# A change to a kernel

A Trainium2 kernel in raw Bass. Each change is traced through the code before it is run; then its result is given, and at the end why.

## The inputs

From the reference program:

~~~python
D_MODEL = 1024
BATCH = 1
SEQ = 256
DEPTH = 2
GRID_W = 64
HEAD_DIM = 64
EPS = 1e-6
ROPE_THETA = 10000.0
Q_BLOCK = 128
NEG_INF = -1e30
NA_HEADS = 4
NA_WIN_ROWS = 8
NA_WIN_COLS = 16
GQA_Q_HEADS = 6
GQA_KV_HEADS = 2
DIL_GROUPS = ((128, 1), (512, 4), (2048, 16))
DIL_HEADS_PER_GROUP = 2
DIL_HEADS = len(DIL_GROUPS) * DIL_HEADS_PER_GROUP
QA_W = NA_HEADS * HEAD_DIM
QB_W = GQA_Q_HEADS * HEAD_DIM
QC_W = DIL_HEADS * HEAD_DIM
KA_W = NA_HEADS * HEAD_DIM
KB_W = GQA_KV_HEADS * HEAD_DIM
KC_W = DIL_HEADS * HEAD_DIM
Q_W = QA_W + QB_W + QC_W
KV_W = KA_W + KB_W + KC_W
N_BRANCHES = 3
GATE_W = N_BRANCHES * D_MODEL
IN_W = Q_W + 2 * KV_W + GATE_W
BR_A = NA_HEADS * HEAD_DIM
BR_B = GQA_Q_HEADS * HEAD_DIM
BR_C = DIL_HEADS_PER_GROUP * HEAD_DIM
BRANCH_W = BR_A + BR_B + BR_C
FFN_DIM = 2816
N_EXPERTS = 8
TOP_K = 2
EXPERT_DIM = 3584
kernel_name = 'hybrid_gated_mixer_encoder'
_drawn_inputs = setup_inputs
def setup_inputs(seed: int = 0) -> dict:
    key = jax.random.key(seed)
    ks = jax.random.split(key, 12)
    n_dense = (DEPTH + 1) // 2
    n_moe = DEPTH // 2
    f32 = jnp.float32
    nrm = jax.random.normal
    x = nrm(ks[0], (BATCH, SEQ, D_MODEL), f32)
    norm_gains = 1.0 + 0.1 * nrm(ks[1], (DEPTH, 2, D_MODEL), f32)
    w_in = nrm(ks[2], (DEPTH, D_MODEL, IN_W), f32) * D_MODEL ** -0.5
    qk_gains = 1.0 + 0.1 * nrm(ks[3], (DEPTH, 3, 2, HEAD_DIM), f32)
    na_rpb = 0.1 * nrm(ks[4], (DEPTH, NA_HEADS, 2 * NA_WIN_ROWS - 1, 2 * NA_WIN_COLS - 1), f32)
    branch_scale = jnp.concatenate([
        jnp.full((BR_A,), BR_A ** -0.5, f32),
        jnp.full((BR_B,), BR_B ** -0.5, f32),
        jnp.full((BR_C,), BR_C ** -0.5, f32)])
    w_branch = nrm(ks[5], (DEPTH, BRANCH_W, D_MODEL), f32) * branch_scale[None, :, None]
    w_out = nrm(ks[6], (DEPTH, D_MODEL, D_MODEL), f32) * D_MODEL ** -0.5
    ffn_w_gu = nrm(ks[7], (n_dense, D_MODEL, 2 * FFN_DIM), f32) * D_MODEL ** -0.5
    ffn_w_down = nrm(ks[8], (n_dense, FFN_DIM, D_MODEL), f32) * FFN_DIM ** -0.5
    moe_router = nrm(ks[9], (n_moe, D_MODEL, N_EXPERTS), f32) * D_MODEL ** -0.5
    moe_w_gu = nrm(ks[10], (n_moe, N_EXPERTS, D_MODEL, 2 * EXPERT_DIM), f32) * D_MODEL ** -0.5
    moe_w_down = nrm(ks[11], (n_moe, N_EXPERTS, EXPERT_DIM, D_MODEL), f32) * EXPERT_DIM ** -0.5
    return {'x': x, 'norm_gains': norm_gains, 'w_in': w_in, 'qk_gains': qk_gains,
            'na_rpb': na_rpb, 'w_branch': w_branch, 'w_out': w_out,
            'ffn_w_gu': ffn_w_gu, 'ffn_w_down': ffn_w_down, 'moe_router': moe_router,
            'moe_w_gu': moe_w_gu, 'moe_w_down': moe_w_down}
def setup_inputs(seed=0):
    import zlib
    import numpy as np
    out = dict(_drawn_inputs(seed))
    spreads = {}
    factors = {}
    for name, (base, spread) in spreads.items():
        noise = np.random.default_rng([zlib.crc32(name.encode()), seed]).standard_normal(out[name].shape)
        drawn = base * np.exp(spread * noise) if base else spread * noise
        out[name] = __import__('jax').numpy.asarray(drawn.astype(out[name].dtype))
    for name, factor in factors.items():
        out[name] = (out[name] * factor).astype(out[name].dtype)
    return out
~~~

## The kernel

This version passes the check below. Parts that the changes do not touch are left out, as marked.

~~~python
from contextlib import ExitStack
import numpy as np
import concourse.bass as bass
from concourse import mybir
F32 = mybir.dt.float32
F32R = mybir.dt.float32r
I32 = mybir.dt.int32
ALU = mybir.AluOpType
ACT = mybir.ActivationFunctionType
AX_X = mybir.AxisListType.X
P = 128
SEQ, D_MODEL, DEPTH = 256, 1024, 2
BLOCKS = SEQ // P
DC = D_MODEL // P
HEAD = 64
GRID_W = 64
GRID_ROWS = SEQ // GRID_W
EPS = 1e-6
SCALE = HEAD ** -0.5
# ... lines 20 to 36 left out
FFN = 2816
EXPERTS, EXPERT_DIM = 8, 3584
SLOTS = 128
ROUNDS = -(-SEQ // SLOTS)
TILE = 2048
COLS = 512
# ... lines 43 to 46 left out
FFN_COLS = 256
# ... lines 48 to 59 left out
C_IOTA8 = C_IOTA + SLOTS
C_BAND = C_IOTA8 + EXPERTS
C_MOD4 = C_BAND + BLOCKS * SEQ
C_MOD16 = C_MOD4 + 4
C_COLM = C_MOD16 + 16
C_ROPE = C_COLM + GRID_W
# ... lines 66 to 71 stand in the diff
    for c in range(DIL_PER_GROUP):
        tiles = [((NA_HEADS + GQA_Q) // 2 + g, Q_HEADS // 2 + (NA_HEADS + GQA_KV) // 2 + g, c)
# ... lines 74 to 101 left out
    for layer in range(DEPTH):
# ... lines 103 to 124 left out
MOE = moe_tiles()
ND = len(DENSE)
PLACE = {t: n for n, t in enumerate(DENSE)}
WIDTH = [OC * 256 if kind == "branch" else TILE for kind, _, _ in DENSE] + [TILE] * len(MOE)
MOE_PLACE = {t: j for j, t in enumerate(MOE)}
def build(nc, x_in, norm_gains, w_in, qk_gains, na_rpb, w_branch, w_out, ffn_w_gu, ffn_w_down,
# ... lines 131 to 141 left out
    with ExitStack() as ctx:
        def sb(name, cols, dt=F32, scope=ctx):
            return scope.enter_context(nc.sbuf_tensor(name, [P, cols], dt))
        def sb_split(name, cols):
            with ExitStack() as scope:
                raw = sb(name, cols, F32, scope)
            return raw, sb(name + "_lo", cols, F32R)
        def sem(name):
            return ctx.enter_context(nc.semaphore(name))
# ... lines 151 to 158 stand in the diff
        qk_gain = sb("qk_gain", 6 * HEAD)
        gain_rows = sb("gain_rows", P)
        gainT = sb("gainT", 2 * DEPTH * DC)
        router_sb = sb("router_sb", DC * EXPERTS)
        router_hi, router_lo = sb("router_hi", DC * EXPERTS, F32R), sb("router_lo", DC * EXPERTS, F32R)
        neg_half = sb("neg_half", BLOCKS * QK_HEADS)
        sumsq = sb("sumsq", 2 * BLOCKS)
        rstd = sb("rstd", BLOCKS)
        head_ss = sb("head_ss", BLOCKS * QK_HEADS)
        head_rstd = sb("head_rstd", BLOCKS * QK_HEADS)
        neg_max = sb("neg_max", NU * BLOCKS)
        exp_sum = sb("exp_sum", NU * BLOCKS)
        exp_rsum = sb("exp_rsum", NU * BLOCKS)
        route = sb("route", 11 * BLOCKS * EXPERTS)
        pick = sb("pick", 9 * BLOCKS)
# ... lines 174 to 180 stand in the diff
            qkT_area = sb("qkT_area", QK_HEADS // 2 * SEQ, F32, early)
            bias_sb = sb("bias_sb", BLOCKS * NA_HEADS * SEQ, F32, early)
            probT_area = sb("probT_area", 6 * SEQ, F32, early)
            rope_tab = sb("rope_tab", 4 * 2 * BLOCKS * HEAD, F32, early)
            gate_area = sb("gate_area", 3 * DC * SEQ, F32, early)
            score_area = sb("score_area", BLOCKS * 3 * SEQ, F32, early)
# ... lines 187 to 193 stand in the diff
        hi_slot = [w_hi[:, s * TILE:(s + 1) * TILE] for s in range(HI_RING)]
        v_sb = v_area[:, :].rearrange("p (b n) -> p b n", b=BLOCKS)
# ... lines 196 to 201 left out
        hT = [pair(a_hi, a_lo, DC * SEQ, SEQ), pair(b_hi, b_lo, DC * SEQ, SEQ)]
        oT = pair(b_hi, b_lo, OC * SEQ, SEQ)
# ... lines 204 to 210 stand in the diff
        square = [score_area[:, i * COLS:(i + 1) * COLS] for i in range(2)]
        gate_y = [a[:, 0:2 * SEQ].rearrange("p (b t) -> p b t", b=2) for a in (score_area, prob_area)]
# ... lines 213 to 245 left out
        slot_weight = cut(1)
        logitsT = weigh.rearrange("p b t -> p (b t)")[0:EXPERTS, :]
        def route_tile(i):
            return route[:, i * BLOCKS * EXPERTS:(i + 1) * BLOCKS * EXPERTS].rearrange("p (b e) -> p b e", b=BLOCKS)
        lg, eq, cand, is_first, lg2, is_second, sel, gate, rank, gate_t, rank_t = [route_tile(i) for i in range(11)]
        rank_x, gate_x = [v.rearrange("p b e -> p (b e)").rearrange("p (e b) -> p e b", b=BLOCKS) for v in (rank_t, gate_t)]
        two = 2 * BLOCKS
        row_of = rows_f[:, 0:two * EXPERTS].rearrange("p (k b e) -> p k b e", k=2, b=BLOCKS)
        row_at = rows_f[:, two * EXPERTS:(two + BLOCKS) * EXPERTS].rearrange("p (b e) -> p b e", b=BLOCKS)
        row_f = rows_f[:, (two + BLOCKS) * EXPERTS:]
        def pick_tile(i):
            return pick[:, i * BLOCKS:(i + 1) * BLOCKS]
        x_loaded, ident_loaded, gains_loaded, cst_loaded = [sem(f"x_block{b}_loaded") for b in range(BLOCKS)], sem("ident_loaded"), sem("gains_loaded"), sem("cst_loaded")
        router_loaded, router_hi_ready, router_ready = sem("router_loaded"), sem("router_hi_ready"), sem("router_ready")
        logitsT_done, logitsT_ready = sem("logitsT_done"), sem("logitsT_ready")
# ... lines 261 to 286 left out
        choose_ready, weigh_ready, picked_done, picked_ready = (
# ... lines 288 to 293 stand in the diff
        placeT_done, placeT_ready = sem("placeT_done"), sem("placeT_ready")
        silu_done, act_ready, actT_done, actT_ready = sem("silu_done"), sem("act_ready"), sem("actT_done"), sem("actT_ready")
        y_hi_ready, y_ready, scattered = sem("y_hi_ready"), sem("y_ready"), sem("scattered")
        dve_step = sem("dve_step")
# ... lines 298 to 307 left out
            return bank[g] if s == 0 else bank[4 + 2 * (s % 2) + g]
# ... lines 309 to 314 stand in the diff
            act.wait_ge(*landed)
            if free is not None:
                act.wait_ge(w_used, free)
            nc.scalar.copy(hi_slot[n % HI_RING][:, 0:WIDTH[n]], raw[:, 0:WIDTH[n]]).then_inc(hi_ready, 1)
        def split_lo(eng, n, slot, hi_count, begun=False):
            eng.wait_ge(hi_ready, hi_count)
            cols = slice(WIDTH[n] // 2 if begun else 0, WIDTH[n])
            raw, hi, lo = [v[:, cols] for v in (raw_slot[slot], hi_slot[n % HI_RING], lo_slot[slot])]
            eng.tensor_tensor(lo, raw, hi, ALU.subtract).then_inc(lo_ready, 1)
# ... lines 324 to 356 left out
        def passes(eng, first_picks, body, next_round=None):
            def one_round(first_item):
                first = isinstance(first_item, int)
# ... lines 360 to 373 left out
        def _(sp):
            def source(kind, layer, n):
                def rows(w):
                    return w.rearrange("(c p) n -> p c n", p=P)
                if kind == "qkv":
                    col = n // 2 * COLS
# ... lines 380 to 388 left out
                col = n * FFN_COLS + (FFN if kind == "u" else 0)
                return rows(ffn_w_gu[layer])[:, :, col:col + FFN_COLS]
            for b in range(BLOCKS):
                sp.dma_start(x[:, b, :], x_in[b * P:(b + 1) * P, :]).then_inc(x_loaded[b], 16)
            sp.dma_start(cst[:, C_IDENT:C_TRI], constants[:, C_IDENT:C_TRI]).then_inc(ident_loaded, 16)
            sp.dma_start(gain_rows[0:2 * DEPTH * DC, :], norm_gains.rearrange("l k (c p) -> (l k c) p", p=P))\
                .then_inc(gains_loaded, 16)
            for n, tile in enumerate(DENSE):
                if n == 2:
# ... lines 398 to 400 left out
                    sp.dma_start(attn_cst[:, :], constants[:, C_BAND:C_ZERO]).then_inc(cst_loaded, 16)
                    sp.dma_start(cst[:, C_TRI:], constants[:, C_TRI:C_BAND]).then_inc(cst_loaded, 16)
                    sp.dma_start(router, moe_router[0].rearrange("(c p) e -> p c e", p=P)).then_inc(router_loaded, 16)
                src = source(*tile)
                dst = raw_slot[n % DENSE_RING][:, 0:int(np.prod(src.shape[1:]))]
                if n >= DENSE_RING:
                    sp.wait_ge(w_used, n - DENSE_RING + 1)
                sp.dma_start(dst.rearrange("p (c n) -> p c n", c=src.shape[1]), src)\
                    .then_inc(slot_landed[n % DENSE_RING], 16)
            def load_tile(j, e):
                kind, f, half = MOE[j]
# ... lines 412 to 414 left out
                else:
                    col = f * COLS + (EXPERT_DIM if kind == "u" else 0)
                    w = moe_w_gu[0, e].rearrange("(c p) n -> p c n", p=P)
                    src = w[:, 4 * half:4 * half + 4, col:col + COLS]
                slot = moe_slot(j)
                sp.dma_start(raw_slot[slot].rearrange("p (c n) -> p c n", c=src.shape[1]), src)\
                    .then_inc(slot_landed[slot], 16)
            def load_first(before, e):
                for j in range(MOE_RING):
# ... lines 424 to 433 stand in the diff
                    load_tile(j, e)
                    if pick_next and j == MOE_TILES // 2:
                        load_picked(item, e)
            def load_round(first_item):
# ... lines 438 to 443 stand in the diff
                if slot < DENSE_RING:
                    sp.wait_ge(w_used, ND - DENSE_RING + dense_order.index(slot) + 1)
                elif slot < DENSE_RING + attn_slots:
                    sp.wait_ge(oT_ready, DEPTH * NU)
                else:
                    sp.wait_ge(merged_ready, DEPTH * DC)
                load_tile(j, 0)
            load_round(0)
            if OVER:
                sp.wait_ge(most_ready, 1)
# ... lines 454 to 458 left out
            sp.wait_ge(x_final, 1)
            sp.dma_start(out.rearrange("(b p) n -> p b n", p=P), x).then_inc(stored, 16)
            sp.wait_ge(stored, 16)
        @block.gpsimd
        def _(pool):
            steps = [0]
            def own(ins):
                steps[0] += 1
                ins.then_inc(pool_step, 1)
                pool.wait_ge(pool_step, steps[0])
# ... lines 469 to 482 left out
            def norm_power(k):
                for b in range(BLOCKS):
                    first, second = [sumsq[:, 2 * b + half:2 * b + half + 1] for half in range(2)]
                    pool.wait_ge(sumsq_done, 2 * BLOCKS * k + 2 * b + 2)
                    own(nc.gpsimd.tensor_scalar(first, first, second, EPS, ALU.add, ALU.add))
                    nc.gpsimd.tensor_tensor(rstd[:, b:b + 1], first, neg_half[:, 0:1], ALU.pow).then_inc(rstd_ready, 1)
            def head_power(layer, n):
# ... lines 490 to 493 left out
                half = neg_half[:, 0:BLOCKS * (hi - lo)].rearrange("p (b h) -> p b h", b=BLOCKS)
                nc.gpsimd.tensor_tensor(hr[:, :, lo:hi], v, half, ALU.pow).then_inc(head_rstd_ready, 1)
# ... lines 496 to 518 left out
            def bias_mask(layer):
                pool.wait_ge(bias_loaded, 16 * BLOCKS * 2 * NA_HEADS * (layer + 1))
                v = bias_sb[:, :].rearrange("p (n c) -> p n c", c=GRID_W)
                nc.gpsimd.tensor_tensor(v, v, colmask.unsqueeze(1).broadcast_to([P, v.shape[1], GRID_W]),
                                        ALU.add).then_inc(bias_ready, 1)
            for layer in range(DEPTH):
                first = PLACE[("qkv", layer, 0)]
# ... lines 526 to 542 left out
            for b in range(BLOCKS):
                nc.gpsimd.tensor_tensor(h[:, b, :], h[:, b, :], gain_row, ALU.mult).then_inc(h_scaled, 1)
# ... lines 545 to 548 left out
            own(nc.gpsimd.tensor_tensor(row_at, row_at, ranks, ALU.add))
            own(nc.gpsimd.tensor_scalar(rank, ranks, float(SLOTS), 2.0 * NO_ROW, ALU.is_ge, ALU.mult))
            own(nc.gpsimd.tensor_tensor(row_at, row_at, rank, ALU.add))
            for k, onehot in enumerate((is_first, is_second)):
                own(nc.gpsimd.tensor_tensor(row_of[:, k], row_at, onehot, ALU.mult))
            for n in (EXPERTS // 2, EXPERTS // 4, 1):
                v = row_of.rearrange("p k b e -> p (k b) e")
# ... lines 556 to 561 stand in the diff
                for b in range(BLOCKS):
# ... lines 563 to 568 stand in the diff
            split = Splitter(act, "hi")
            def norm_squares(k):
                for b in range(BLOCKS):
                    if k == 0:
                        act.wait_ge(x_loaded[b], 16)
                    for half in range(2):
                        if k:
                            act.wait_ge(x_ready, 4 * (k - 1) + 2 * b + half + 1)
                            act.wait_ge(rstd_ready, BLOCKS * k)
                        cols = slice(half * 512, (half + 1) * 512)
                        nc.scalar.activation(h[:, b, cols], x[:, b, cols], ACT.Square, scale=D_MODEL ** -0.5,
                                             accum_out=sumsq[:, 2 * b + half:2 * b + half + 1]).then_inc(sumsq_done, 1)
            def hT_hi(k):
                for c in range(DC):
# ... lines 583 to 588 left out
                    nc.scalar.activation(hT[k % 2][0][:, c, :], bank[4 + c % 4][:, c // 4 * SEQ:(c // 4 + 1) * SEQ],
                                         ACT.Copy, scale=gains[:, k, c:c + 1]).then_inc(hT_hi_ready, 1)
            def qkv_out(layer):
                for i in range(QKV_TILES):
# ... lines 593 to 606 left out
                    if 0 < width < COLS:
                        nc.scalar.copy(qk_sb[:, b, n * COLS:QK_W], bank[i % 4][:, 0:width])
                        nc.scalar.copy(v_sb[:, b, 0:COLS - width], bank[i % 4][:, width:]).then_inc(qkv_copied, 1)
                    elif width:
                        nc.scalar.copy(qk_sb[:, b, n * COLS:(n + 1) * COLS], bank[i % 4][:, :]).then_inc(qkv_copied, 1)
# ... lines 612 to 620 left out
            def exponents(layer, u):
# ... lines 622 to 624 left out
                for b in range(BLOCKS):
                    if kind == "B":
                        s = next(i for i, t in enumerate(SCORE_TILES) if t == (u, 0))
                        src, scale = bank[s % 3][:, b * SEQ:(b + 1) * SEQ], SCALE
                    else:
                        src, scale = score_area[:, b * n:(b + 1) * n], 1.0
# ... lines 631 to 642 left out
            def oT_hi_part(layer, u):
                rows, chunk = o_place(u)
                act.wait_ge(pv_done, NU * layer + u + 1)
                nc.scalar.copy(oT[0][rows, chunk, :], bank[3][rows, 0:SEQ]).then_inc(oT_hi_ready, 1)
# ... lines 647 to 649 left out
            def merged_hi_part(layer, m):
                act.wait_ge(merged_sum, DC * layer + m + 1)
                nc.scalar.copy(mergedT[0][:, m, :], gate_sum[m % 2]).then_inc(merged_hi_ready, 1)
            for layer in range(DEPTH):
# ... lines 654 to 701 left out
                if layer % 2 == 0:
                    for s in range(FFN_STEPS):
                        gate_tile = used(layer // 2, "g", s)
                        split.dense(gate_tile + 2)
                        if layer == 0 and 2 <= s < 6:
                            n = EXPERTS // 4
                            act.dma_start(
# ... lines 709 to 714 stand in the diff
                        nc.scalar.activation(ffn_act[s % 2], ffn_bank(s, 0)[:, :], ACT.Silu)\
                            .then_inc(ffn_silu_done, 1)
# ... lines 717 to 720 left out
            def picked_hi_part(item):
                for g in range(2):
                    act.wait_ge(picked_done, item * 2 + (g + 1))
                    nc.scalar.copy(pickedT[0][:, 4 * g:4 * g + 4, :].rearrange("p c t -> p (c t)"),
                                   bank[4 + g][:, :]).then_inc(picked_hi, 1)
# ... lines 726 to 728 left out
            def expert(item, e, more, first):
                def act_hi_part(f):
# ... lines 731 to 733 left out
                    nc.scalar.copy(actT[0][:, f % 2].rearrange("p j t -> p (j t)"), bank[6][:, :]).then_inc(act_hi, 1)
# ... lines 735 to 744 left out
                act_hi_part(FBLOCKS - 1)
                split.moe(item, MOE_TILES)
# ... lines 747 to 756 stand in the diff
            passes(act, first_picks, expert)
        @block.vector
        def _(dve):
            steps = [0]
            def own(ins):
                steps[0] += 1
                ins.then_inc(dve_step, 1)
                dve.wait_ge(dve_step, steps[0])
# ... lines 765 to 782 left out
            def head_sums(layer, i):
# ... lines 784 to 786 left out
                nc.vector.tensor_reduce(ss[:, b, 8 * n:8 * n + heads],
                                        square[i % 2][:, 0:heads * HEAD].rearrange("p (h d) -> p h d", d=HEAD),
                                        AX_X, ALU.add).then_inc(ss_done, 1)
# ... lines 790 to 827 left out
            def masked_scores(layer, u):
                tiles, _, _, kind = UNITS[u]
                n = len(tiles) * SEQ
                if kind != "B":
# ... lines 832 to 853 left out
                    dve.wait_ge(score_masked, len(MASKED_TILES) * layer + MASKED_TILES.index(s) + 1)
                    nc.vector.tensor_reduce(nmax[:, u, :], score_area[:, 0:BLOCKS * n].rearrange("p (b k) -> p b k", b=BLOCKS),
                                            AX_X, ALU.max, negate=True).then_inc(max_ready, 1)
                else:
# ... lines 858 to 861 left out
                    nc.vector.tensor_scalar(nmax[:, u, :], nmax[:, u, :], SCALE, None, ALU.mult).then_inc(max_ready, 1)
# ... lines 863 to 870 left out
            def oT_lo_part(layer, u):
                rows, chunk = o_place(u)
                dve.wait_ge(oT_hi_ready, NU * layer + u + 1)
                nc.vector.tensor_tensor(oT[1][rows, chunk, :], bank[3][rows, 0:SEQ], oT[0][rows, chunk, :],
                                        ALU.subtract).then_inc(oT_ready, 1)
            def merge(layer, m):
# ... lines 877 to 887 left out
                nc.vector.tensor_tensor(gate_yc[s], c[:, 0:SEQ], gatesT[:, 2 * DC + m, :], ALU.mult).then_inc(y_read, 1)
                dve.wait_ge(y_read, k + 1)
                own(nc.vector.tensor_tensor(gate_yab[s], gate_y[s][:, 0, :], gate_y[s][:, 1, :], ALU.add))
                nc.vector.tensor_tensor(gate_sum[s], gate_yab[s], gate_yc[s], ALU.add).then_inc(merged_sum, 1)
# ... lines 892 to 895 left out
            def split_router():
# ... lines 897 to 899 left out
                nc.vector.tensor_tensor(router_lo[:, :], router_sb[:, :], router_hi[:, :], ALU.subtract).then_inc(router_ready, 1)
            def add_residual(k, last_tile):
                for i in range(4):
# ... lines 903 to 907 left out
                    nc.vector.tensor_tensor(v, v, bank[i][:, :], ALU.add).then_inc(x_ready, 1)
            split = Splitter(dve, "lo")
            for layer in range(DEPTH):
                first = PLACE[("qkv", layer, 0)]
# ... lines 912 to 951 left out
                if layer % 2 == 0:
                    for s in range(FFN_STEPS):
# ... lines 954 to 964 left out
                        nc.vector.tensor_tensor(lo, ffn_act[s % 2], hi, ALU.subtract).then_inc(ffn_act_ready, 1)
# ... lines 966 to 968 left out
            v0, i0, v1, i1, gap, ex, den, w0, w1 = [pick_tile(i) for i in range(9)]
# ... lines 970 to 980 left out
            nc.vector.tensor_copy(logitsT, bank[0][0:EXPERTS, 0:SEQ]).then_inc(logitsT_ready, 1)
# ... lines 982 to 986 left out
            nc.vector.tensor_tensor(gap, v1, v0, ALU.subtract).then_inc(gap_ready, 1)
            nc.vector.tensor_tensor(sel, is_first, is_second, ALU.add).then_inc(sel_ready, 1)
# ... lines 989 to 995 left out
            nc.vector.tensor_copy(gate_x, gate.rearrange("p b e -> p e b")).then_inc(banks_read, 4)
# ... lines 997 to 999 left out
            nc.vector.tensor_scalar(rank_x, rank.rearrange("p b e -> p e b"), -1000.0, None, ALU.add).then_inc(ranks_ready, 1)
            dve.wait_ge(ranks_ready, 1)
            nc.vector.tensor_reduce(most[:, 0:1], bank[1][:, BLOCKS * EXPERTS:(BLOCKS + 1) * EXPERTS],
                                    AX_X, ALU.max).then_inc(most_ready, 1)
            def over_slots(v):
                return v.unsqueeze(2).broadcast_to([P, BLOCKS, SLOTS])
            def choose_tokens(item, e):
# ... lines 1007 to 1013 stand in the diff
                dve.wait_ge(picked_hi, item * 2 + (g + 1))
                nc.vector.tensor_tensor(lo, bank[4 + g][:, :], hi, ALU.subtract).then_inc(picked_ready, 1)
            def first_picks(item):
                choose_tokens(item, 0)
                split.moe(item, 1)
# ... lines 1019 to 1025 stand in the diff
                    up_tile = MOE_PLACE[("u", f, 1)]
                    split.moe(item, up_tile + 1 + 2)
                    dve.wait_ge(silu_done, item * FBLOCKS + f + 1)
                    dve.wait_ge(w_used, moe_used(item, up_tile))
                    nc.vector.tensor_tensor(moe_act[f % 2], moe_act[f % 2], bank[3][:, :], ALU.mult).then_inc(act_ready, 1)
                def act_split(f):
                    if f < FBLOCKS - 1:
                        split.moe(item, MOE_PLACE[("g", f + 1, 1)] + 1 + 2)
                    hi, lo = [v[:, f % 2].rearrange("p j t -> p (j t)") for v in actT]
                    dve.wait_ge(act_hi, item * FBLOCKS + f + 1)
# ... lines 1036 to 1074 stand in the diff
            passes(dve, first_picks, expert, next_round)
            dve.drain().then_inc(x_final, 1)
        @block.tensor
        def _(pe):
# ... lines 1079 to 1093 left out
            def norm_transposes(k):
                if k == 0:
                    pe.wait_ge(ident_loaded, 16)
                    pe.wait_ge(gains_loaded, 16)
                    rows = 2 * DEPTH * DC
                    nc.tensor.transpose(bank[0][:, 0:rows], gain_rows[0:rows, :], ident[0:rows, 0:rows]).then_inc(gainT_done, 1)
# ... lines 1100 to 1111 left out
            def scores(layer, u):
                for g, (qc, kc, half) in enumerate(UNITS[u][0]):
                    s = SCORE_TILES.index((u, g))
                    if s >= 3:
# ... lines 1116 to 1118 left out
                        else:
                            pe.wait_ge(score_masked, len(MASKED_TILES) * layer + MASKED_TILES.index(s - 3) + 1)
                    rows = slice(half * HEAD, (half + 1) * HEAD)
# ... lines 1122 to 1125 left out
            def prob_transposes(layer, u):
# ... lines 1127 to 1129 left out
                for g in range(len(tiles)):
# ... lines 1131 to 1133 left out
                    for kc in range(2):
                        for b in range(BLOCKS):
                            col = b * n + g * SEQ + kc * P
# ... lines 1137 to 1139 left out
            def values(layer, u):
                vcols = UNITS[u][1]
                pe.wait_ge(probT_ready, NS * layer + SCORE_TILES.index((u, len(vcols) - 1)) + 1)
                if NU * layer + u:
                    pe.wait_ge(oT_ready, NU * layer + u)
                rows, _ = o_place(u)
# ... lines 1146 to 1148 left out
            def attention(layer):
                x_hi, x_lo = hT[0]
                for n in range(QKV_TILES // 2):
                    for half in range(2):
                        w = dense_tile("qkv", layer, 2 * n + half, 4)
                        for b in range(BLOCKS):
# ... lines 1155 to 1157 left out
                            for c in range(4):
                                rows = 4 * half + c
                                tok = slice(b * P, (b + 1) * P)
                                if n == 0 and b == 0:
                                    pe.wait_ge(hT_ready, DC * 2 * layer + rows + 1)
# ... lines 1163 to 1183 left out
                for g in range(QKT_PAIRS):
# ... lines 1185 to 1190 left out
                    if g >= 4:
                        pe.wait_ge(qkT_ready[1], len(QKT_ACT) * layer + QKT_ACT.index(g - 4) + 1)
# ... lines 1193 to 1238 left out
            def rows_product(actT, w, chunks, first, last):
                for i in range(4):
                    tok, col = slice(i // 2 * P, (i // 2 + 1) * P), slice(i % 2 * 512, (i % 2 + 1) * 512)
# ... lines 1242 to 1284 left out
            for b in range(BLOCKS):
                last = nc.tensor.transpose(bank[0][:, SEQ + b * EXPERTS:SEQ + (b + 1) * EXPERTS],
                                           logitsT[:, b * P:(b + 1) * P], ident[0:EXPERTS, 0:EXPERTS])
# ... lines 1288 to 1290 left out
            nc.tensor.matmul(bank[1][:, 0:EXPERTS], tri, sel[:, 0, :], start=True, stop=True)
            nc.tensor.matmul(bank[1][:, EXPERTS:2 * EXPERTS], ones, sel[:, 0, :], start=True, stop=False)
            nc.tensor.matmul(bank[1][:, EXPERTS:2 * EXPERTS], tri, sel[:, 1, :], start=False, stop=True)
# ... lines 1294 to 1300 stand in the diff
                                                h[:, b, c * P:(c + 1) * P], choose[:, b, :],
                                                start=(b == 0), stop=(b == BLOCKS - 1))
                    if c % 4 == 3:
                        last.then_inc(picked_done, 1)
            def picked_transposes(item):
                pe.wait_ge(picked_loaded, item * 16)
                for c in range(DC):
                    last = nc.tensor.transpose(bank[4 + c // 4][:, (c % 4) * SLOTS:(c % 4 + 1) * SLOTS],
                                               picked[:, c * P:(c + 1) * P], ident)
                    if c % 4 == 3:
                        last.then_inc(picked_done, 1)
            def first_picks(item):
# ... lines 1313 to 1325 stand in the diff
                            else:
                                pe.wait_ge(act_ready, item * FBLOCKS + f)
                        for c in range(4):
                            rows = 4 * half + c
                            last = product(bank[2 + "gu".index(kind)][:, :], (pickedT[0][:, rows, :], pickedT[1][:, rows, :]),
                                           (w[0][:, c, :], w[1][:, c, :]), rows == 0, rows == DC - 1)
                        last.then_inc(w_used, 1)
                def act_transposes(f):
# ... lines 1334 to 1341 stand in the diff
                def down(f, half):
                    w = moe_tile(item, "d", f, half, 2)
                    if half == 0:
# ... lines 1345 to 1352 left out
                for f in range(FBLOCKS):
                    up("g", f)
                    if f:
# ... lines 1356 to 1363 stand in the diff
                        last.then_inc(placeT_done, 1)
# ... lines 1365 to 1369 left out
                down(FBLOCKS - 1, 0)
# ... lines 1371 to 1379 stand in the diff
                    last.then_inc(scattered, 1)
            passes(pe, first_picks, expert)
def constant_table():
    t = np.zeros((P, C_END), np.float32)
# ... lines 1384 to 1403 left out
    for b in range(BLOCKS):
        pos = b * P + p
        row, col, line = angles(pos // GRID_W, HEAD // 2), angles(pos % GRID_W, HEAD // 2), angles(pos, HEAD)
# ... lines 1407 to 1428 left out
        args.append(nc.dram_tensor(name, a.shape, mybir.dt.from_np(a.dtype), kind="ExternalInput").ap())
# ... lines 1430 to 1433 left out
~~~

## The check

Each version is built for the chip and then run in the instruction-level simulator with its race detector on. The run must end, and the outputs must be finite and agree with the reference within bounds. A version can fail by a data race, a semaphore race, a deadlock, NaN or inf, wrong values, a read of memory that it has not written, or a refusal by the build. The simulator fills memory that was never written with NaN and refuses most reads of bytes that still belong to an earlier tile.

## Change 1, to the kernel above

~~~diff
--- before.py
+++ after.py
@@ -66,6 +66,7 @@
 C_ZERO = C_ROPE + 2 * 2 * BLOCKS * HEAD
 C_END = C_ZERO + D_MODEL
 NO_ROW = EXPERTS * SLOTS
+NO_Y = NO_ROW - SLOTS
 def softmax_units():
     v0 = 0
     units = []
@@ -151,8 +152,8 @@
         bank = [ctx.enter_context(nc.psum_tensor(f"bank{i}", [P, 512], F32)) for i in range(8)]
         w_hi = sb("w_hi", HI_RING * TILE, F32R)
         slots = [sb_split(f"w_slot{i}", TILE) for i in range(DENSE_RING)]
-        (a_raw, a_hi), a_lo = sb_split("a", DC * SEQ), sb("a_lo_part", DC * SEQ, F32R)
-        b_hi, b_lo = sb("b_hi", DC * SEQ, F32R), sb("b_lo", DC * SEQ, F32R)
+        (a_raw, a_hi), (a2_raw, a_lo) = sb_split("a", DC * SEQ), sb_split("a2", DC * SEQ)
+        (b_raw, b_hi), (b2_raw, b_lo) = sb_split("b", DC * SEQ), sb_split("b2", DC * SEQ)
         x_sb = sb("x_sb", BLOCKS * D_MODEL)
         h_sb = sb("h_sb", BLOCKS * D_MODEL)
         cst = sb("cst", C_BAND)
@@ -174,7 +175,9 @@
         most = sb("most", 1, I32)
         rows_f = sb("rows_f", 3 * BLOCKS * EXPERTS + 2 * BLOCKS)
         rows_i = sb("rows_i", 2 * BLOCKS, I32)
+        came_i = sb("came_i", 2 * BLOCKS, I32)
         picked_rows = nc.dram_tensor("picked_rows", (NO_ROW + 1, D_MODEL), F32).ap()
+        y_rows = nc.dram_tensor("y_rows", (NO_Y + 1, D_MODEL), F32).ap()
         with ExitStack() as early:
             attn_cst = sb("attn_cst", C_ZERO - C_BAND, F32, early)
             v_area = sb("v_area", BLOCKS * KV_W, F32, early)
@@ -187,7 +190,7 @@
             prob_area = sb("prob_area", BLOCKS * 3 * SEQ, F32, early)
         slots += [sb_split(f"w_slot{i}", TILE) for i in range(DENSE_RING, MOE_RING)]
         moe_area = sb("moe_area", 2 * COLS + 2 * BLOCKS * SLOTS + 1)
-        y_hi, y_lo = sb("y_hi", D_MODEL, F32R), sb("y_lo", D_MODEL, F32R)
+        (y_raw, y_hi), y_lo = sb_split("y", D_MODEL), sb("y_lo_part", D_MODEL, F32R)
         placeT = sb("placeT", SEQ, F32R)
         raw_slot = [raw[:, :] for raw, _ in slots]
         lo_slot = [lo[:, :] for _, lo in slots]
@@ -204,7 +207,8 @@
         mergedT = pair(a_hi, a_lo, DC * SEQ, SEQ)
         ffn_actT = [v.rearrange("p (s j) t -> p s j t", s=2) for v in pair(a_hi, a_lo, 4 * SEQ, SEQ)]
         pickedT = pair(a_hi, a_lo, DC * SLOTS, SLOTS)
-        picked = a_raw[:, DC * SLOTS:DC * SLOTS + D_MODEL]
+        picked, *more_rows = [v[:, DC * SLOTS:DC * SLOTS + D_MODEL] for v in (a_raw, a2_raw, b_raw, b2_raw)]
+        came = [picked, *more_rows]
         actT = [v.rearrange("p (f j) t -> p f j t", f=2) for v in pair(b_hi, b_lo, 2 * JB * SLOTS, SLOTS)]
         qkT = qkT_area[:, :].rearrange("p (c t) -> p c t", t=SEQ)
         bias = bias_sb[:, :].rearrange("p (b h k) -> p b h k", b=BLOCKS, h=NA_HEADS)
@@ -288,6 +292,7 @@
             sem("weigh_ready"), sem("choose_ready"), sem("picked_done"), sem("picked_ready"))
         picked_hi, act_hi = sem("picked_hi"), sem("act_hi")
         gain_row_loaded, h_scaled = sem("gain_row_loaded"), sem("h_scaled")
+        no_row_zeroed, y_copied, y_stored, came_ready = sem("no_row_zeroed"), sem("y_copied"), sem("y_stored"), sem("came_ready")
         rows_zeroed, ranks_ready, dispatched, picked_loaded = (
             sem("rows_zeroed"), sem("ranks_ready"), sem("dispatched"), sem("picked_loaded"))
         banks_read = sem("banks_read")
@@ -309,6 +314,10 @@
         def o_place(u):
             col = UNITS[u][2]
             return slice(col % P, col % P + HEAD), col // P
+        def by_expert(rows):
+            return rows[0:rows.shape[0] - 1, :].rearrange("(e t) n -> e t n", t=SLOTS)
+        def on_chip(item):
+            return item - (EXPERTS - 2)
         def moe_slot(j):
             return slot_order[j % MOE_RING]
         def split_hi(act, n, landed, raw, free):
@@ -424,10 +433,9 @@
                     sp.wait_ge(w_used, moe_used(before, MOE_TILES - MOE_RING + j))
                     load_tile(j, e)
             def load_picked(item, e):
-                by_expert = picked_rows[0:NO_ROW, :].rearrange("(e t) n -> e t n", t=SLOTS)
                 sp.wait_ge(dispatched, 16 * 2 * BLOCKS)
                 sp.wait_ge(picked_done, item * 2 + 2)
-                sp.dma_start(picked, by_expert[e + 1]).then_inc(picked_loaded, 16)
+                sp.dma_start(picked, by_expert(picked_rows)[e + 1]).then_inc(picked_loaded, 16)
             def load_rest(item, e, pick_next=False):
                 for j in range(MOE_RING, MOE_TILES):
                     sp.wait_ge(w_used, moe_used(item, j - MOE_RING))
@@ -438,6 +446,9 @@
                 with sp.Fori(0, EXPERTS - 1) as e:
                     load_rest(first_item + e, e, isinstance(first_item, int))
                     load_first(first_item + e, e + 1)
+                    if isinstance(first_item, int):
+                        sp.wait_ge(y_copied, (first_item + e) * 2 + 2)
+                        sp.dma_start(by_expert(y_rows)[e], y_raw[:, :]).then_inc(y_stored, 16)
                 load_rest(first_item + (EXPERTS - 1), EXPERTS - 1)
             for j in range(MOE_RING):
                 slot = slot_order[j]
@@ -556,6 +567,7 @@
                 total = row_f.unsqueeze(2) if n == 1 else v[:, :, 0:n]
                 own(nc.gpsimd.tensor_tensor(total, v[:, :, 0:n], v[:, :, n:2 * n], ALU.add))
             own(nc.gpsimd.tensor_scalar(rows_i[:, :], row_f, float(NO_ROW), None, ALU.min))
+            own(nc.gpsimd.tensor_scalar(came_i[:, :], row_f, float(NO_Y), None, ALU.min))
             pool.wait_ge(rows_zeroed, 16 * 4)
             pool.wait_ge(h_scaled, BLOCKS)
             for k in range(2):
@@ -563,6 +575,12 @@
                     i = k * BLOCKS + b
                     nc.gpsimd.indirect_dma_start(picked_rows, bass.IndirectOffsetOnAxis(ap=rows_i[:, i:i + 1], axis=0),
                                                  h[:, b, :], None).then_inc(dispatched, 16)
+            pool.wait_ge(no_row_zeroed, 16)
+            pool.wait_ge(picked_done, 2 * EXPERTS)
+            pool.wait_ge(y_stored, 16 * (EXPERTS - 1))
+            for i in range(2 * BLOCKS):
+                nc.gpsimd.indirect_dma_start(came[i], None, y_rows,
+                                             bass.IndirectOffsetOnAxis(ap=came_i[:, i:i + 1], axis=0)).then_inc(came_ready, 16)
         @block.scalar
         def _(act):
             gains_by_layer = qk_gains.rearrange("l a b d -> l (a b d)")
@@ -709,6 +727,8 @@
                                 picked_rows[(s - 2) * n * P:(s - 1) * n * P, :].rearrange("(e p) n -> p e n", p=P),
                                 constants[:, C_ZERO:C_END].unsqueeze(1).broadcast_to([P, n, D_MODEL]))\
                                 .then_inc(rows_zeroed, 16)
+                        if layer == 0 and s == 6:
+                            act.dma_start(y_rows[NO_Y:NO_Y + 1, :], constants[0:1, C_ZERO:C_END]).then_inc(no_row_zeroed, 16)
                         act.wait_ge(w_used, gate_tile)
                         if s >= 2:
                             act.wait_ge(ffn_act_ready, s - 1)
@@ -747,10 +767,17 @@
                 if more:
                     split.moe(item + 1, 2)
                 act.wait_ge(w_used, moe_used(item, MOE_TILES - 1))
-                act.wait_ge(placeT_ready, item + 1)
-                for g in range(2):
-                    nc.scalar.activation(y_hi[:, g * 512:(g + 1) * 512], bank[g][:, :], ACT.Copy,
-                                         scale=slot_weight).then_inc(y_hi_ready, 1)
+                if first and more:
+                    act.wait_ge(picked_hi, item * 2 + 2)
+                    for g in range(2):
+                        nc.scalar.copy(y_raw[:, g * 512:(g + 1) * 512], bank[g][:, :]).then_inc(y_copied, 1)
+                else:
+                    act.wait_ge(placeT_ready, on_chip(item))
+                    if first:
+                        act.wait_ge(y_stored, 16 * (EXPERTS - 1))
+                    for g in range(2):
+                        nc.scalar.activation(y_hi[:, g * 512:(g + 1) * 512], bank[g][:, :], ACT.Copy,
+                                             scale=slot_weight).then_inc(y_hi_ready, 1)
                 if more:
                     split.moe(item + 1, 3)
                     picked_hi_part(item + 1)
@@ -1007,7 +1034,7 @@
                 nc.vector.tensor_tensor(choose, iota.unsqueeze(1).broadcast_to([P, BLOCKS, SLOTS]),
                                         over_slots(rank_x[:, e, :]), ALU.is_equal).then_inc(choose_ready, 1)
             def weigh_tokens(item, e):
-                dve.wait_ge(choose_ready, item + 1)
+                dve.wait_ge(choose_ready, on_chip(item) + 1)
                 nc.vector.tensor_tensor(weigh, choose, over_slots(gate_x[:, e, :]), ALU.mult).then_inc(weigh_ready, 1)
             def picked_lo_part(item, g):
                 hi, lo = [v[:, 4 * g:4 * g + 4, :].rearrange("p c t -> p (c t)") for v in pickedT]
@@ -1019,7 +1046,8 @@
                 picked_lo_part(item, 0)
                 split.moe(item, 2)
                 picked_lo_part(item, 1)
-                weigh_tokens(item, 0)
+                if not isinstance(item, int):
+                    weigh_tokens(item, 0)
                 split.moe(item, 3)
             def expert(item, e, more, first):
                 def act_product(f):
@@ -1036,39 +1064,55 @@
                     nc.vector.tensor_tensor(lo, bank[6][:, :], hi, ALU.subtract).then_inc(actT_ready, 1)
                 def add_rows(first, end):
                     for i in range(first, end):
-                        dve.wait_ge(scattered, item * 4 + (i + 1))
+                        dve.wait_ge(scattered, (on_chip(item) - 1) * 4 + (i + 1))
                         v = x[:, i // 2, (i % 2) * 512:(i % 2 + 1) * 512]
                         nc.vector.tensor_tensor(v, v, bank[SCATTER_BANKS[i]][:, :], ALU.add).then_inc(banks_read, 1)
+                def add_came(i):
+                    k, b = divmod(i, BLOCKS)
+                    dve.wait_ge(came_ready, 16 * 2 * BLOCKS)
+                    nc.vector.scalar_tensor_tensor(out=x[:, b, :], in0=came[i], scalar=(w0, w1)[k][:, b:b + 1], in1=x[:, b, :],
+                                                   op0=ALU.mult, op1=ALU.add).then_inc(dve_step, 1)
+                    steps[0] += 1
+                    dve.wait_ge(dve_step, steps[0])
+                scatters = not (first and more)
+                if first and not more:
+                    choose_tokens(item, e)
+                    weigh_tokens(item, e)
                 for f in range(FBLOCKS):
                     if f:
                         act_split(f - 1)
                     act_product(f)
-                    if f == 0:
-                        dve.wait_ge(placeT_done, item + 1)
+                    if f == 0 and scatters:
+                        dve.wait_ge(placeT_done, on_chip(item))
                         nc.vector.tensor_copy(placeT[:, :], bank[7][:, 0:SEQ])
                         nc.vector.tensor_reduce(slot_weight, bank[7][:, SEQ:], AX_X, ALU.add).then_inc(placeT_ready, 1)
-                    if f == 1 and more:
+                    if f == 1 and more and not first:
                         choose_tokens(item + 1, e + 1)
-                    if f == 3 and more:
+                    if f == 3 and more and not first:
                         weigh_tokens(item + 1, e + 1)
+                    if f >= 3 and first and not more:
+                        add_came(f - 3)
                 split.moe(item, MOE_PLACE[("d", FBLOCKS - 2, 0)] + 1 + 2)
                 act_split(FBLOCKS - 1)
                 split.moe(item, MOE_TILES)
                 if more:
                     split.moe(item + 1, 2)
-                dve.wait_ge(placeT_ready, item + 1)
-                for g in range(2):
-                    col = slice(g * 512, (g + 1) * 512)
-                    dve.wait_ge(y_hi_ready, item * 2 + (g + 1))
-                    nc.vector.scalar_tensor_tensor(out=y_lo[:, col], in0=bank[g][:, :], scalar=slot_weight,
-                                                   in1=y_hi[:, col], op0=ALU.mult, op1=ALU.subtract).then_inc(y_ready, 1)
+                if scatters:
+                    dve.wait_ge(placeT_ready, on_chip(item))
+                    for g in range(2):
+                        col = slice(g * 512, (g + 1) * 512)
+                        dve.wait_ge(y_hi_ready, (on_chip(item) - 1) * 2 + (g + 1))
+                        nc.vector.scalar_tensor_tensor(out=y_lo[:, col], in0=bank[g][:, :], scalar=slot_weight,
+                                                       in1=y_hi[:, col], op0=ALU.mult, op1=ALU.subtract).then_inc(y_ready, 1)
                 for g in range(2):
                     if more:
                         picked_lo_part(item + 1, g)
-                    add_rows(g, g + 1)
+                    if scatters:
+                        add_rows(g, g + 1)
                 if more:
                     split.moe(item + 1, 3)
-                add_rows(2, 4)
+                if scatters:
+                    add_rows(2, 4)
             def next_round(r):
                 nc.vector.tensor_scalar(rank_t, rank_t, -float(SLOTS), None, ALU.add).then_inc(expert_rank, 1)
                 dve.wait_ge(expert_rank, r)
@@ -1294,7 +1338,7 @@
             nc.tensor.matmul(bank[1][:, 2 * EXPERTS:3 * EXPERTS], ones, sel[:, 0, :], start=True, stop=False)
             nc.tensor.matmul(bank[1][:, 2 * EXPERTS:3 * EXPERTS], ones, sel[:, 1, :], start=False, stop=True).then_inc(rank_done, 1)
             def gather(item):
-                pe.wait_ge(choose_ready, item + 1)
+                pe.wait_ge(choose_ready, 1 if isinstance(item, int) else on_chip(item) + 1)
                 for c in range(DC):
                     for b in range(BLOCKS):
                         last = nc.tensor.matmul(bank[4 + c // 4][:, (c % 4) * SLOTS:(c % 4 + 1) * SLOTS],
@@ -1313,13 +1357,14 @@
                 pe.wait_ge(h_scaled, BLOCKS)
                 gather(item)
             def expert(item, e, more, first):
+                scatters = not (first and more)
                 def up(kind, f):
                     for half in range(2):
                         w = moe_tile(item, kind, f, half, 4)
                         if f == 0 and kind == "g":
                             pe.wait_ge(picked_ready, item * 2 + half + 1)
-                        if f == 0 and half == 0:
-                            pe.wait_ge(banks_read, item * 4 + 1 + "gu".index(kind))
+                        if f == 0 and half == 0 and not first:
+                            pe.wait_ge(banks_read, (on_chip(item) - 1) * 4 + 1 + "gu".index(kind))
                         if f and half == 0:
                             if kind == "g":
                                 pe.wait_ge(silu_done, item * FBLOCKS + f)
@@ -1334,8 +1379,8 @@
                     pe.wait_ge(act_ready, item * FBLOCKS + f + 1)
                     if f:
                         pe.wait_ge(actT_ready, item * FBLOCKS + f)
-                    else:
-                        pe.wait_ge(banks_read, item * 4 + 3)
+                    elif not first:
+                        pe.wait_ge(banks_read, (on_chip(item) - 1) * 4 + 3)
                     for j in range(JB):
                         last = nc.tensor.transpose(bank[6][:, j * P:(j + 1) * P], moe_act[f % 2][:, j * P:(j + 1) * P], ident)
                     last.then_inc(actT_done, 1)
@@ -1356,8 +1401,11 @@
                         act_transposes(f - 1)
                     up("u", f)
                     if f == 0:
-                        pe.wait_ge(banks_read, item * 4 + 4)
-                        pe.wait_ge(weigh_ready, item + 1)
+                        if not scatters:
+                            continue
+                        if not first:
+                            pe.wait_ge(banks_read, (on_chip(item) - 1) * 4 + 4)
+                        pe.wait_ge(weigh_ready, on_chip(item))
                         for i, table in enumerate((choose, weigh)):
                             for b in range(BLOCKS):
                                 last = nc.tensor.transpose(bank[7][:, i * SEQ + b * P:i * SEQ + (b + 1) * P], table[:, b, :], ident)
@@ -1371,9 +1419,9 @@
                 down(FBLOCKS - 1, 1)
                 if more:
                     picked_transposes(item + 1) if first else gather(item + 1)
-                for i in range(4):
+                for i in range(4 if scatters else 0):
                     if i < 2:
-                        pe.wait_ge(y_ready, item * 2 + i + 1)
+                        pe.wait_ge(y_ready, (on_chip(item) - 1) * 2 + i + 1)
                     for y in (y_hi, y_lo):
                         last = nc.tensor.matmul(bank[SCATTER_BANKS[i]][:, :], placeT[:, (i // 2) * P:(i // 2 + 1) * P],
                                                 y[:, (i % 2) * 512:(i % 2 + 1) * 512], start=y is y_hi, stop=y is y_lo)
~~~

### Trace

1. Hunks in order.
- NO_Y = 1024 - 128 = 896.
- a_lo, b_hi, b_lo become sb_split pairs, adding raw views a2_raw, b_raw, b2_raw.
- came_i (2 int32 columns per k) and the DRAM tensor y_rows (897 x 1024) are added.
- y_hi becomes a split with raw view y_raw.
- came is four 1024-column views at columns 1024..2047.
- Semaphores no_row_zeroed, y_copied, y_stored and came_ready are added, with by_expert and on_chip(item) = item - 6.
- SP stores y_raw per expert in round 0. Pool builds came_i and gathers y_rows. ACT zeroes row 896 and copies banks 0 and 1 to y_raw for items 0..6.
- DVE and PE skip place and scatter for items 0..6. Counts on choose, weigh, placeT, y_hi, y_ready, scattered and banks_read are rebased.

2. Are the raw views legal and free? `sb_split` closes the raw scope and allocates the F32R tensor at the same place, so sizes do not grow. Names "a2_lo", "b_lo", "b2_lo", "y_lo" and "y_lo_part" do not clash. pickedT takes columns 0..1023 of a_hi and a_lo. actT takes 2*JB*SLOTS = 2*4*128 = 1024 columns of b_hi and b_lo. The came views start at column 1024, so they are disjoint from both.

3. Do the rebased counts agree? Round 0 runs choose_tokens(0,0), so choose_ready is 1. Item 7 then makes it 2, and weigh_tokens waits for on_chip(7)+1 = 2. Item 8 makes it 3. The counts of items 0 to 7 agree.

4. Is choose overwritten too early at item 7? Its earlier reader is gather(0). DVE waited picked_hi for item 0, which ACT incremented after picked_done. The item 8 write follows `dve.wait_ge(placeT_done, on_chip(item))`. Ordered.

5. Does dropping banks_read for first items leave PSUM open? At item 0, gather waits choose_ready 1, and DVE reaches choose only after its router reads, including the most reduction of bank 1. From item 0 to item 1, banks 2 and 3 are read before act_ready, which PE waits in act_transposes(6). Bank 6's reuse depends on an actT_ready wait for the last block inside down, whose lines are left out.

Banks 0 and 1 formerly had the y_ready chain. Now ACT copies them, then runs picked_hi_part(item+1). DVE's picked_lo_part waits that, and PE waits `picked_ready, item * 2 + half + 1` before item+1's first up. ScalarE's queue is strict FIFO, so the bank reads precede down(0) of the next item.

6. Does `continue` skip anything else? Lines 1365 to 1369 are left out; what they do at f = 0 is not shown.

7. Are the gathered rows right? row_f for expert e, rank r is e*128 + r. Experts 0..6 occupy 0..895. Expert 7 gives 896 or more, and overflow tokens carry +2048; both clip to 896. Row 896 is written at s == 6 of layer 0 (11 steps, so s = 6 exists), and pool waits no_row_zeroed 16. Stores e = 0..6 write 128 rows each, 896 in all, with no unwritten row. Pool waits y_stored 112, which is the total of seven stores, so partial completions of several DMAs cannot meet it early.

8. Is came free when the gathers land? picked_done >= 16 means the transposes of items 0..7 have finished, so picked is dead, and earlier PE reads of a and b precede it. DVE waits came_ready 64, the total of four gathers. add_came runs at f = 3..6, i = 0..3, with (w0, w1)[k] and block b; dve_step waits order the two adds into each x block. The scalar_tensor_tensor operands are all SBUF on 128 partitions.

9. Can it hang? Item 7's add_came needs store 6. SP needs y_copied 14 after load_first(6, 7). ACT reaches that copy after split.moe(7, 2), whose tiles load_first already brought, and after w_used for item 6. No cycle shows.

10. Is y_raw free when ACT refills it? This is a single buffer. SP: `sp.wait_ge(y_copied, (first_item + e) * 2 + 2)`, then `sp.dma_start(by_expert(y_rows)[e], y_raw[:, :]).then_inc(y_stored, 16)`. ACT at item 0 copies, y_copied = 2, and SP issues store 0, which reads y_raw. ACT at item 1 waits w_used for item 1's last tile, then `act.wait_ge(picked_hi, item * 2 + 2)`, that is 4, then writes y_raw. picked_hi is incremented by ACT itself in picked_hi_part, so it says nothing of the store. A wait for y_stored >= 16 is needed here and is absent.

11. Does another chain order it? y_stored is waited only by pool at 112 and by ACT in the branch `if first:` of item 7, also at 112. That covers store 6 against y_hi, not stores 0..5 against items 1..6. The remaining link is the w_used wait: item 1's later tiles are DMAs that SP issued after store 0. The Trainium skill's DMA page says that within one queue of one SDMA engine a later completion implies the earlier descriptor has finished reading. It also says completion is not FIFO per issuing engine, and that the ordering an author has is the completion semaphore.

12. How strong is that link? On silicon, a 128-partition store and a 128-partition weight load both use 16 engines, so the read would very likely be finished. No semaphore states it, though. A detector that orders DMAs by semaphores sees store 0's read of y_raw and ACT's write at item 1 as unordered, and the same for each pair up to store 5 and item 6. The reuse is many weight loads later, so values would probably stay right.

13. Forecast: the counts, PSUM reuse, row indices and gathers hold on the printed lines. The fault met first is the write of y_raw at item 1 with no wait on y_stored, a data race. A pass remains possible if the detector credits read order on one DMA queue. Wrong values and a hang rank far below.

Verdict before the run: it fails with a data race (chance of passing: 27 in 100).

### Result

The version passed the check.

## Why change 1 passed

A near version was refused by the build:

~~~text
AssertionError: tensor_tensor on nc.gpsimd: max with in0 dt.float32, in1 dt.float32 and out dt.float32 has no Pool-engine datapath: with a floating-point out the Pool engine runs only pow, or add, subtract and mult on floating-point inputs (neuron-cc: NCC_IBIR766 "the Pool engine only supports pow/add/subtract/mult for float TensorTensor", or NCC_IXCG966 / NCC_IXCG083 when in0 is a 32- or 64-bit integer); use nc.vector.tensor_tensor
  line 1481, in kernel: build(nc, *args, out)
  line 473, in build: @block.gpsimd
  line 571, in _: own(nc.gpsimd.tensor_tensor(rank_f, rank_f, row_f, ALU.max))
~~~

From that version to this one (the hunks that bear on the fault; one other is left out):

~~~diff
--- before.py
+++ after.py
@@ -67,4 +67,5 @@
 C_END = C_ZERO + D_MODEL
 NO_ROW = EXPERTS * SLOTS
+NO_Y = NO_ROW - SLOTS
 def softmax_units():
     v0 = 0
@@ -177,5 +178,5 @@
         came_i = sb("came_i", 2 * BLOCKS, I32)
         picked_rows = nc.dram_tensor("picked_rows", (NO_ROW + 1, D_MODEL), F32).ap()
-        y_rows = nc.dram_tensor("y_rows", (NO_ROW + 1, D_MODEL), F32).ap()
+        y_rows = nc.dram_tensor("y_rows", (NO_Y + 1, D_MODEL), F32).ap()
         with ExitStack() as early:
             attn_cst = sb("attn_cst", C_ZERO - C_BAND, F32, early)
@@ -316,5 +316,5 @@
             return slice(col % P, col % P + HEAD), col // P
         def by_expert(rows):
-            return rows[0:NO_ROW, :].rearrange("(e t) n -> e t n", t=SLOTS)
+            return rows[0:rows.shape[0] - 1, :].rearrange("(e t) n -> e t n", t=SLOTS)
         def on_chip(item):
             return item - (EXPERTS - 2)
@@ -568,7 +568,5 @@
                 own(nc.gpsimd.tensor_tensor(total, v[:, :, 0:n], v[:, :, n:2 * n], ALU.add))
             own(nc.gpsimd.tensor_scalar(rows_i[:, :], row_f, float(NO_ROW), None, ALU.min))
-            own(nc.gpsimd.tensor_scalar(rank_f, row_f, float(NO_ROW - SLOTS), float(NO_ROW), ALU.is_ge, ALU.mult))
-            own(nc.gpsimd.tensor_tensor(rank_f, rank_f, row_f, ALU.max))
-            own(nc.gpsimd.tensor_scalar(came_i[:, :], rank_f, float(NO_ROW), None, ALU.min))
+            own(nc.gpsimd.tensor_scalar(came_i[:, :], row_f, float(NO_Y), None, ALU.min))
             pool.wait_ge(rows_zeroed, 16 * 4)
             pool.wait_ge(h_scaled, BLOCKS)
@@ -731,5 +729,5 @@
                                 .then_inc(rows_zeroed, 16)
                         if layer == 0 and s == 6:
-                            act.dma_start(y_rows[NO_ROW:NO_ROW + 1, :], constants[0:1, C_ZERO:C_END]).then_inc(no_row_zeroed, 16)
+                            act.dma_start(y_rows[NO_Y:NO_Y + 1, :], constants[0:1, C_ZERO:C_END]).then_inc(no_row_zeroed, 16)
                         act.wait_ge(w_used, gate_tile)
                         if s >= 2:
~~~

The place that could most easily have broken is the reuse of y_raw. SP issues `sp.dma_start(by_expert(y_rows)[e], y_raw[:, :])` for one expert, and ACT overwrites y_raw for the next expert without waiting on y_stored. What closes it is ACT's own wait on slot_landed for the item's last tile, in `split.moe(item, MOE_TILES)`. That last tile is loaded by load_rest, which SP issues after the store. Its slot_landed count therefore comes from later descriptors on SP's row, and both transfers span 128 partitions, hence 16 engines. The Trainium skill's DMA page states that when a later descriptor in one queue of an engine completes, an earlier one has finished reading. A read is all that matters here. That the detector credits this order is likely; the pass prints no such line.

The near version failed elsewhere. It kept the zero row at NO_ROW, so rows of expert 7 had to be pushed there by `own(nc.gpsimd.tensor_tensor(rank_f, rank_f, row_f, ALU.max))`. The message gives the rule: a float-output Pool tensor_tensor runs only pow, add, subtract and mult. This version puts the zero row at NO_Y, 896, so one `tensor_scalar` with ALU.min, the form already used for rows_i, sends both expert 7 and overflow rows there.

On a chip. No chip run of this version is shown, and a pass in the simulator leaves that open.

The trace in hindsight. Step 10 is false where it says a wait for y_stored >= 16 "is needed here and is absent". Step 11 found the right chain, the later weight tiles behind w_used, and quoted the rule that an earlier descriptor has finished reading. It then set that aside with "completion is not FIFO per issuing engine", which concerns earlier writes and transfers on fewer engines; the hazard here is an earlier read.

Step 12's "No semaphore states it" is also wrong: full counts on slot_landed come from all 16 engines, after the store's read on each, and lead through the split and the matmul to w_used. What the detector credits was assumed, and the data race that step 13 forecast from it did not come. Step 8 is loose where it speaks of the transposes of items 0..7: item 0's two counts of picked_done come from the matmuls of gather, and only items 1..7 use picked_transposes; its conclusion about picked stands. The order in the `sp.Fori` body, store first and the next trip's load_rest after, showed the link.

Step 7 checked came_i's values but no step checked its Pool instruction for legality, which is where the near version fell. The recounted semaphore values in step 3 hold for items 0 to 7.

To carry over. When a single buffer is stored by DMA and refilled without a wait on the store, look for a later full-count DMA on the same queue and engines whose completion reaches the writer, since that covers the store's read. For an added Pool tensor_tensor with a float output, check the op against pow, add, subtract and mult.
